# A change to a kernel

A Trainium2 kernel in raw Bass for eight cores. Each change is traced through the code before it is run; then its result is given, and at the end why.

## The inputs

From the reference program:

~~~python
D_MODEL = 1024
BATCH = 2
SEQ = 16384
DEPTH = 4
DEC_BATCH = 8
DEC_SEQ = 32
PAST_LEN = 4096
CHUNK = 64
D_MIX = D_MODEL
D_A = D_MIX // 2
N_A_HEADS = 4
A_HEAD_DIM = D_A // N_A_HEADS
GMLP_CHUNK = 128
D_B = D_MIX // 4
POOL_WINDOWS = (2, 4, 8, 16)
N_POOL_GROUPS = len(POOL_WINDOWS)
POOL_GROUP = D_B // N_POOL_GROUPS
POOL_HIST = max(POOL_WINDOWS) - 1
D_C = D_MIX - D_A - D_B
CONV_W = 3
CONV_HIST = CONV_W - 1
D_IN = 2 * D_A + D_B + 3 * D_C
D_FF = 11 * D_MODEL // 4
EPS = 1e-6
kernel_name = 'hybrid_stream_gmlp_pool_shortconv'
def setup_inputs(seed: int = 0) -> dict:
    key = jax.random.key(seed)
    ks = jax.random.split(key, 24)
    f32 = jnp.float32
    nrm = lambda k, s, sc: jax.random.normal(k, s, f32) * sc
    return {
        'x_prompt': nrm(ks[0], (BATCH, SEQ, D_MODEL), 1.0),
        'x_sample': nrm(ks[1], (DEC_BATCH, DEC_SEQ, D_MODEL), 1.0),
        'state_pool': nrm(ks[2], (DEPTH, DEC_BATCH, POOL_HIST, D_B), 1.0),
        'state_conv': nrm(ks[3], (DEPTH, DEC_BATCH, CONV_HIST, D_C), 1.0),
        'state_ffn_conv': nrm(ks[4], (DEPTH, DEC_BATCH, CONV_HIST, 2 * D_FF), 1.0),
        'norm1_g': 1.0 + nrm(ks[5], (DEPTH, D_MODEL), 0.02),
        'w_in': nrm(ks[6], (DEPTH, D_MODEL, D_IN), D_MODEL ** -0.5),
        'w_s': nrm(ks[7], (DEPTH, N_A_HEADS, GMLP_CHUNK, GMLP_CHUNK), 0.5 * GMLP_CHUNK ** -0.5),
        'b_s': 1.0 + nrm(ks[8], (DEPTH, N_A_HEADS, GMLP_CHUNK), 0.1),
        'w_pool': nrm(ks[9], (DEPTH, N_POOL_GROUPS, POOL_GROUP, POOL_GROUP), POOL_GROUP ** -0.5),
        'pool_scale': 1.0 + nrm(ks[10], (DEPTH, D_B), 0.1),
        'w_conv': nrm(ks[11], (DEPTH, CONV_W, D_C), CONV_W ** -0.5),
        'w_out': nrm(ks[12], (DEPTH, D_MIX, D_MODEL), D_MIX ** -0.5),
        'norm2_g': 1.0 + nrm(ks[13], (DEPTH, D_MODEL), 0.02),
        'w_up': nrm(ks[14], (DEPTH, D_MODEL, 2 * D_FF), D_MODEL ** -0.5),
        'w_fconv': nrm(ks[15], (DEPTH, CONV_W, 2 * D_FF), CONV_W ** -0.5),
        'b_fconv': nrm(ks[16], (DEPTH, 2 * D_FF), 0.02),
        'w_down': nrm(ks[17], (DEPTH, D_FF, D_MODEL), D_FF ** -0.5),
        'final_g': 1.0 + nrm(ks[18], (D_MODEL,), 0.02),
    }
~~~

## The kernel

This version passes the check below. Parts that the changes do not touch are left out, as marked.

~~~python
import numpy as np
import concourse.bass as bass
import concourse.mybir as mybir
from concourse.bass_utils import run_bass_kernel_spmd
F32 = mybir.dt.float32
BF16 = mybir.dt.bfloat16
F16 = mybir.dt.float16
ALU = mybir.AluOpType
AF = mybir.ActivationFunctionType
D = 1024
KC = 8
DEPTH = 4
DFF = 2816
NJ = 22
NCH = 44
# ... lines 16 to 19 left out
HALO = 384
# ... lines 21 to 31 left out
LC = SHIFT + GAP + SAMP
BSW = 128 + LC
# ... lines 34 to 38 left out
O_WF = O_WCV + DEPTH * 2 * 3
O_BF = O_WF + DEPTH * NCH * 3
# ... lines 41 to 46 left out
class Tile:
    def __init__(self, idx, tok0, T, cut, last, out=None):
# ... lines 49 to 62 left out
        self.first = idx == 0
        self.last = last
        self.nreal = T - (GAP + SAMP if last else 0)
        self.px = PX if last else 0
        self.xn = "x%d" % (idx % 2)
    def units(self, start, cut):
# ... lines 69 to 74 left out
def make_tiles():
    ts = [Tile(0, 0, 1024, (576, 640, 704, 704), False, out=(128, 256, 384, 384))]
    for i in range(1, 4):
        ts.append(Tile(i, 1024 + 896 * (i - 1), 896, (448,) * DEPTH, False))
    t0 = 1024 + 896 * 3
    ts.append(Tile(4, t0, NTOK - t0 + GAP + SAMP, (410,) * DEPTH, True))
    return ts
class Count:
    def __init__(self, step=1):
        self.handle, self.step, self.n, self.at, self.was = None, step, 0, {}, {}
    def inc(self, *key):
        self.n += self.step
        self.at[key] = self.n
        return self.handle, self.step
    def also(self, *key):
        self.at[key] = self.n
    def again(self, handle):
        self.handle, self.n, self.was, self.at = handle, 0, self.at, {}
class Queue:
# ... lines 94 to 96 left out
    def wait_ge(self, count, *key):
        if count.handle is None:
            return
        v = count.was[key]
        if self.seen.get(count, 0) < v:
            self.seen[count] = v
            self.e.wait_ge(count.handle, v)
# ... lines 104 to 106 left out
    def matmul(self, *a, **k):
        return self
    def activation(self, *a, **k):
        return self
# ... lines 111 to 122 left out
    def then_inc(self, *a):
        return self
# ... lines 125 to 143 left out
def build():
# ... lines 145 to 160 left out
    bs2_d = din("bs2", [128, DEPTH * BSW])
# ... lines 162 to 181 left out
    bs2 = sb("bs2_b", [128, DEPTH * BSW], BF16)
    wpool = sb("wpool_b", [128, DEPTH * 2, 128], BF16)
    ones_b = sb("ones_b", [128, 128], BF16)
# ... lines 185 to 220 left out
    T = TW
# ... lines 222 to 233 left out
    s_f = [[cv.skip([128, 2, FW], F32) for _ in range(NF)] for _ in range(2)]
# ... lines 235 to 237 left out
    cv.t = sb("union", [128, ub // 4], F32)
    u_b, vt, P, A1, A2, acc, Q, d_b = [cv.view(s) for s in (s_u, s_vt, s_P, s_A1, s_A2, s_acc, s_Q, s_d)]
    hid_t = cv.view(s_hid)
    at = [0]
    u_b, P, A1, A2, acc, Q, d_b, hid, ycat = [Cols(b_, at) for b_ in (u_b, P, A1, A2, acc, Q, d_b, hid_t, ycat_t)]
    fscr = [[cv.view(s) for s in r] for r in s_f]
    nq = [cv.t[:, nqo + i * SQW:nqo + (i + 1) * SQW] for i in range(6)]
    ycf = ycat_t[:].rearrange("p a b -> p (a b)").bitcast(F32)
    TN = max(t.T - t.cut[l] for t in tiles for l in range(DEPTH))
    N3, N4 = 7, 6
    hflat = h[:].rearrange("p a b -> p (a b)").bitcast(BF16)
    yflat = ycat_t[:].rearrange("p a b -> p (a b)")
    f0 = s_f[0][0][0] // 2
    fflat = cv.t[:].bitcast(BF16)[:, f0:z0 // 2]
    assert (NP + N3) * TN <= KC * (2 + TMAX) and (2 * NP - N3) * TN <= z0 // 2 - f0
    yq0 = NP * TN // 2
    assert (yq0 + 2 * YQW) <= KC * TW // 2
    def blocks(flat, at_, k, n):
        return flat[:, at_ * TN:(at_ + k) * TN].rearrange("p (a b) -> p a b", a=k)[:, :, 0:n]
    def sums(name, n):
        if name == "T1":
            return [(a, b_ - a, blocks(yflat, a, b_ - a, n)) for a, b_ in T1_AT.values()]
        if name == "T2":
            return [(0, NP, blocks(hflat, 0, NP, n))]
        if name == "T3":
            return [(0, N3, blocks(hflat, NP, N3, n)), (N3, NP - N3, blocks(fflat, 0, NP - N3, n))]
        return [(0, N4, blocks(fflat, NP - N3, N4, n)), (N4, NP - N4, blocks(fflat, NP - N3 + N4, NP - N4, n))]
    zq = cv.t[:, z0 // 4:z0 // 4 + 2 * YQW]
    yq = [zq[:, i * YQW:(i + 1) * YQW] for i in range(2)] + [ycf[:, yq0 + i * YQW:yq0 + (i + 1) * YQW] for i in range(2)]
    xflat = xbuf[1][:].rearrange("p a b -> p (a b)")
    ioff = [0]
    def ix(n, dt=F32):
        o = ioff[0]
        ioff[0] += n if dt == F32 else (n + 1) // 2
        assert ioff[0] <= KC * T1
        return xflat[:, o:o + n] if dt == F32 else xflat[:, o:ioff[0]].bitcast(BF16)[:, 0:n]
    wsTf = ix(DEPTH * 4 * 128).rearrange("p (a b) -> p a b", a=DEPTH * 4)
    maskt = ix(128)
    wsCf = ix(DEPTH * 4 * LC).rearrange("p (a b) -> p a b", a=DEPTH * 4)
    maskC = ix(LC)
    bsf = ix(DEPTH * BSW)
    bsh = ix(DEPTH * BSW, BF16)
    bsr = ix(DEPTH * BSW)
    sffn = ix(DEPTH * NCH * 2).rearrange("p (a b) -> p a b", b=2)
    ftmp = ix(DEPTH * NCH).rearrange("p (a b) -> p a b", b=1)
    dum = sb("dum", [128, 1], F32)
    accb = sb("accb", [128, 3, SQW], BF16)
# ... lines 285 to 290 stand in the diff
        return xbuf[t.idx % 2]
    def block_id(ti, l, i):
        return BLOCKS * (DEPTH * ti + l) + i
    def block_src(i):
        l, b = i // BLOCKS % DEPTH, i % BLOCKS
        if b < B_V:
            return w_in_d[l, b]
        if b < B_U:
            return w_v_d[l, b - B_V]
        if b < B_G:
            return w_in_d[l, 3 + b - B_U]
        if b == B_G:
            return w_in_d[l, 5]
        if b < B_UP:
            return w_out_d[l, b - B_O]
        if b < B_DN:
            return w_up_d[l, b - B_UP]
        return w_dn_d[l, b - B_DN, :, 0:ring_cols(b)]
    def ring_cols(b):
        if b < B_DN or (b - B_DN) % 3 < 2:
            return SLOT
        return 12 * 128
    def quadrants(ti, l, g, s_):
        pa, pb = SLOT_PAIRS[s_]
        w = ringv(block_id(ti, l, B_DN + 3 * g + s_))
        return [w[:, q * (pb - pa) * 128:(q + 1) * (pb - pa) * 128] for q in range(4)]
    def ringv(i):
        return ring[:, i % NSLOT, 0:ring_cols(i % BLOCKS)]
    def in_range(t, l, gi, s):
        if gi == 0:
            return (t.F[l] if s == 2 else t.Q[l]), t.cin[l]
        return t.cin[l], t.T
    def chunks(t, l):
        return [(a, min(128, t.T - a)) for a in range(t.V[l], t.T, 128)]
    def pieces(q0, q1):
        out = []
        a = q0
        while a < q1:
            cs = a // 128 * 128
            out.append((cs, a, min(cs + 128, q1)))
            a = out[-1][2]
# ... lines 332 to 337 stand in the diff
        m = t.D[l] + (t.T - t.D[l]) // 2
        return [(t.D[l], m), (m, t.T)]
    def ffn_items(t, l):
        out = []
        u = ffn_units(t, l)
        fs = 0
        for j0, j1, us in ((0, NFRONT, (0,)), (0, NFRONT, (1,)), (NFRONT, NJ - NBACK, (2,)),
                           (NJ - NBACK, NJ, (0,)), (NJ - NBACK, NJ, (1,))):
            for j in range(j0, j1):
                w = halves(t, l) if us[0] == 2 else [u[us[0]]]
                out.append((j, us[0], w, fs // 2 % NF, fs % 2))
                fs += len(w)
        return out
    def norm_cols(n):
        ti, l, kind, gi = n
        t = tiles[ti]
        if kind == 2:
            return mix_units(t, l)[gi]
        if l == DEPTH:
            return ffn_units(t, DEPTH - 1)[gi]
        if n[:3] == (0, 0, 1):
            r = t.nranges(0, 0) + t.nranges(0, 1)
            return (r[0], r[2], r[1])[gi]
        (a, e_), = t.nranges(l, gi)
        return a, e_
    def norm_gain(n):
        ti, l, kind, gi = n
        return O_FG if l == DEPTH else (O_G1 if kind == 1 else O_G2) + l * KC
    def order(n):
        if n[2] == 1 and n[1] > 0 and n[3] == 0:
            return [m for m, gi in DN_DONE if gi == 0]
        return list(range(KC))
    summed = {}
    for t in tiles:
        for l in range(DEPTH):
            own = [(t.idx, l, 2, 0), (t.idx, l, 2, 1)]
            if l == DEPTH - 1 and not t.last:
                own += [(t.idx + 1, 0, 1, 0), (t.idx + 1, 0, 1, 1)]
            for n in own + [(t.idx, l + 1, 1, 0), (t.idx, l + 1, 1, 1)]:
                summed[n] = len(summed) % 3
    def s_by(S, g):
        return g_s if S == "S1" and g < 2 else v_s
    def after(t, l):
        return t.idx, l + 1, 1
    def left_over(t, l):
        if l:
# ... lines 384 to 390 stand in the diff
    x_in = [Count(16) for _ in range(4)]
    x_act, x_low, cst_in, wp_in, misc_out, v_out = [Count(16) for _ in range(6)]
# ... lines 393 to 399 stand in the diff
    for nm, cs in (("ring", ring_in), ("xin", x_in), ("ini", ini), ("yout", y_out)):
        for i, c_ in enumerate(cs):
            counts["%s%d" % (nm, i)] = c_
    def pe_program(pe):
# ... lines 404 to 412 stand in the diff
            ps_use[key] = b
            return b
        def weights(i):
            pe.wait_ge(ring_in[i % NSLOT], i)
            return ringv(i)
        def norm_sum(n):
            c0, c1 = norm_cols(n)
            b = bank(("sum",) + n, (a_rs,) + n)
            pe.wait_ge(v_init, "ones")
            if n[:3] == (0, 0, 1):
                src = hid_t if n[3] == 0 else ycat_t
                off = norm_cols((0, 0, 1, 1))[1] - norm_cols((0, 0, 1, 1))[0] if n[3] == 2 else 0
                for k in range(KC):
                    pe.wait_ge(*((v_sq,) if n[3] == 0 and k % 2 else (a_sq,)), *n, k)
                    ins = pe.e.matmul(ps[:, b, 0:c1 - c0], ones_b[:], src[:, k, off:off + c1 - c0], start=k == 0, stop=k == KC - 1)
            else:
                pe.wait_ge(*((g_sq,) if n[1:3] == (0, 1) else (v_sq,)), *n, "sum")
                ins = pe.e.matmul(ps[:, b, 0:c1 - c0], ones_b[:], accb[:, summed[n], 0:c1 - c0], start=True, stop=True)
            ins.then_inc(*s_sum.inc(*n))
        def features(i, j, t, l, c0, c1, key, freed, done, gi, first=False):
            wv = weights(i).rearrange("p (t k m) -> p t k m", t=2, k=KC)
            b = bank(key, freed)
            n = (t.idx, l, 1, gi)
            for k in range(KC):
                pe.wait_ge(v_h, *n, k if first and not (t.last and gi) else "all")
                ins = pe.e.matmul(ps[:, b, 0:c1 - c0], wv[:, j, k, :], h[:, k, 2 + c0:2 + c1], start=k == 0, stop=k == KC - 1)
            ins.then_inc(*done)
        def v_chunk(t, l, c_):
            t0, L = c_
            i = block_id(t.idx, l, B_V)
            w0 = weights(i).rearrange("p (k m) -> p k m", k=4)
            w1 = weights(i + 1).rearrange("p (k m) -> p k m", k=4)
            key = (t.idx, l, "v", t0 // 128)
            b = bank(key, (a_in,) + key)
            if t.idx == 0 and l == 0 and t0 < 96:
                pe.wait_ge(v_h, 0, 0, 1, 2, "all")
            pe.wait_ge(v_h, t.idx, l, 1, 0, "all")
            if t0 + L > t.cin[l]:
                pe.wait_ge(v_h, t.idx, l, 1, 1, "all")
            for k in range(KC):
                ins = pe.e.matmul(ps[0:L, b, :], h[:, k, 2 + t0:2 + t0 + L], (w0, w1)[k // 4][:, k % 4, :], start=k == 0, stop=k == KC - 1)
            ins.then_inc(*s_in.inc(*key))
        def mixer(t, l):
            ti = t.idx
            T = t.T
            for gi in range(2):
                if gi == 1:
                    for c_ in chunks(t, l):
                        if c_[0] + c_[1] <= t.cin[l]:
                            v_chunk(t, l, c_)
                for x_, (s, j) in enumerate(IN_ORDER):
                    if gi == 0 and x_ == 2:
                        for n in left_over(t, l):
                            norm_sum(n)
                    if gi == 0 and x_ == 5 and not left_over(t, l):
                        norm_sum((0, 0, 1, 2))
                        norm_sum((0, 0, 1, 1))
                    c0, c1 = in_range(t, l, gi, s)
                    key = (ti, l, gi, s, j)
                    freed = (v_q, ti, l, gi, j) if s == 1 else (a_in,) + key
                    features(block_id(ti, l, s), j, t, l, c0, c1, key, freed, s_in.inc(*key), gi, x_ == 0)
            for c_ in chunks(t, l):
# ... lines 475 to 489 stand in the diff
                    i = 0
                    while i < len(pcs):
                        cs, a, e_ = pcs[i]
                        if cs + 128 > T:
                            pe.e.matmul(ps[:, b, a - q0:e_ - q0], ones_b[r0:r0 + 2, :], bs2[r0:r0 + 2, o_ + 128:o_ + 128 + LC],
                                        start=first_m, stop=False)
                            i += 1
                        elif a > cs or e_ < cs + 128:
                            pe.e.matmul(ps[:, b, a - q0:e_ - q0], ones_b[r0:r0 + 2, :], bs2[r0:r0 + 2, o_ + a - cs:o_ + e_ - cs],
                                        start=first_m, stop=False)
                            i += 1
                        else:
                            j_ = i
                            while j_ < len(pcs) and pcs[j_][0] + 128 <= min(T, q1):
                                j_ += 1
                            nchk = j_ - i
                            rhs = bs2[r0:r0 + 2, o_:o_ + 128]
                            bo = ps[:, b, a - q0:a - q0 + 128 * nchk]
                            if nchk > 1:
                                rhs = rhs.rearrange("p (c q) -> p c q", c=1).broadcast_to([2, nchk, 128])
                                bo = bo.rearrange("p (c q) -> p c q", c=nchk)
                            pe.e.matmul(bo, ones_b[r0:r0 + 2, :], rhs, start=first_m, stop=False)
                            i = j_
# ... lines 513 to 518 stand in the diff
                        if cs + 128 > T:
                            L, wm = T - cs, wsC
# ... lines 521 to 527 stand in the diff
                             s_mix.inc(ti, l, gi, 6 + j), 1)
                for j in range(2):
                    b = bank((ti, l, "p", gi, j), (a_mix, ti, l, gi, j))
                    pe.wait_ge(wp_in, "wp")
                    pe.wait_ge(v_d, ti, l, j)
                    pe.e.matmul(ps[:, b, 0:q1 - q0], wpool[:, l * 2 + j, :], d_b[:, j, q0:q1], start=True, stop=True).then_inc(
                        *s_mix.inc(ti, l, gi, 4 + j))
                if gi == 1:
                    norm_sum((ti, l, 2, 0))
                for m in range(KC):
                    wv = weights(block_id(ti, l, B_O + m // 2)).rearrange("p (t k m) -> p t k m", t=2, k=KC)
                    b = bank((ti, l, "o", m, gi), (v_x, ti, l, 2, m, gi))
                    for x_, k in enumerate((0, 1, 2, 3, 6, 7, 4, 5)):
                        if 4 <= k < 6:
                            pe.wait_ge(a_mix, ti, l, gi, k - 4)
                        else:
                            pe.wait_ge(v_mix, ti, l, gi, k)
                        ins = pe.e.matmul(ps[:, b, 0:q1 - q0], wv[:, m % 2, k, :], ycat[:, k, q0:q1], start=x_ == 0, stop=x_ == KC - 1)
                    ins.then_inc(*s_out.inc(ti, l, m, gi))
        def ffn(t, l):
            ti = t.idx
            for x_, (j, u, us, fi, fh) in enumerate(ffn_items(t, l)):
                wv = weights(block_id(ti, l, B_UP + j)).rearrange("p (k t m) -> p k t m", k=KC, t=2)
                n = us[0][1] - us[0][0]
                if u == 2 and turn[0] % 2:
                    turn[0] += 1
                for t_ in range(2):
                    for hf, (a, e_) in enumerate(us):
                        b = bank((ti, l, "up", j, u, t_, hf), (v_up, ti, l, j, u, t_))
                        if not t.first:
                            pe.wait_ge(a_hist, ti, l, "h")
                        for k in range(KC):
                            pe.wait_ge(v_h, ti, l, 2, min(u, 1), k if x_ == 0 and t_ == 0 else "all")
                            ins = pe.e.matmul(ps[:, b, 0:n + 2], wv[:, k, t_, :], h[:, k, a:e_ + 2], start=k == 0, stop=k == KC - 1)
                    ins.then_inc(*s_up.inc(ti, l, j, u, t_))
                if x_ == 0:
                    norm_sum((ti, l, 2, 1))
            units = ffn_units(t, l)
            nu = t.T - t.cut[l]
            ahead = l == DEPTH - 1 and not t.last
            def gate_of(k, gi):
                pe.wait_ge(g_gate, ti, l, k, 2 if NFRONT <= k < NJ - NBACK else gi)
            def product(name, g, pa=0, pb=NP):
                n = nu
                A, S, T_ = {"P1": (0, None, None), "P2": (1, None, None), "P3": (1, "S4", None), "P4": (3, None, "T4"),
                            "P5": (2, "S1", "T1"), "P6": (0, "S2", "T2"), "P7": (2, "S3", "T3")}[name]
                if name == "P3" and g == NG - 1:
                    A = 2
                fresh = name in ("P1", "P2", "P5") and pa == 0
                b_name = "dA" if name in ("P1", "P6", "P7", "P4") else "dB" if name in ("P5", "P3") else "dC"
                key = (ti, l, b_name, g)
                if fresh:
                    freed = {"dA": (v_x, ti, l, 1, 2 * g + 1, 1), "dB": (v_x, ti, l, 1, 2 * g, 0), "dC": (v_x, ti, l, 1, 2 * g, 1)}
                    ps_at[key] = bank(key, freed[b_name])
                b = ps_at[key]
# ... lines 583 to 585 left out
                for p in range(pa, pb):
# ... lines 587 to 592 left out
                    if T_:
                        i_ = [x for x, (a, k, _) in enumerate(sums(T_, n)) if a <= p < a + k][0]
# ... lines 595 to 597 left out
                    else:
                        k, gi = {"P1": (p, 1), "P2": (NP + p, 1), "P3": (NP + p, 0)}[name]
                        gate_of(k, gi)
                        rhs = hid[:, k, units[gi][0]:units[gi][1]]
                    ins = pe.e.matmul(ps[:, b, 0:n], w, rhs, start=fresh and p == 0, stop=p == NP - 1,
                                      skip_group_check=name in before)
# ... lines 604 to 608 left out
            def plain(m, gi):
                b = bank((ti, l, "d", m, gi), (v_x, ti, l, 1, m, gi))
                c0, c1 = units[gi]
                for k in range(NJ):
# ... lines 613 to 615 left out
                    ins = pe.e.matmul(ps[:, b, 0:c1 - c0], w[:, (c % 16) * 128:(c % 16 + 1) * 128], hid[:, k, c0:c1],
# ... lines 617 to 661 left out
    def act_program(act):
        turn = [0]
        holder = {}
        def copy(out, in_, done, func=AF.Copy, **kw):
            return act.e.activation(out=out, in_=in_, func=func, **kw).then_inc(*done)
        def rs(n):
# ... lines 668 to 671 left out
            copy(r, ps[:, ps_use.get(("sum",) + n, 0), 0:c1 - c0], a_rs.inc(*n, "ln"), AF.Ln, bias=C(O_EPS), scale=1.0 / D)
            act.wait_ge(a_rs, *n, "ln")
            copy(r, r, a_rs.inc(*n), AF.Exp, scale=-0.5)
        def square(n, p, src):
# ... lines 676 to 682 left out
            else:
                turn[0] += 1
                slot = 2 + turn[0] % (4 if n[2] == 2 else 2)
            own = (n[2], slot)
            if own in holder:
                act.wait_ge(*holder[own])
            holder[own] = ((g_sq,) + n + (p,)) if 0 < p < KC - 2 else (by,) + n + ("sum",)
            ps_use[("sq",) + n + (p,)] = slot
            act.wait_ge(*src)
            copy(bufs[slot][:, 0:c1 - c0], xap(t)[:, k, c0:c1], a_sq.inc(*n, p), AF.Square)
        def direct(n, buf, off, ks, src):
            c0, c1 = norm_cols(n)
            for k in ks:
                act.wait_ge(*src(k))
                copy(buf[:, k, off:off + c1 - c0], xap(tiles[0])[:, k, c0:c1], a_sq.inc(*n, k), AF.Square)
        def v_chunk(t, l, c_):
            t0, L = c_
            ci = t0 // 128
            key = (t.idx, l, "v", ci)
            b = ps_use.get(key, 0)
            act.wait_ge(s_in, *key)
            if t.last and L < 128:
                copy(vt[0:L, ci, :], ps[0:L, b, :], a_in.inc(*key, "vt"))
                if l:
                    act.wait_ge(v_out, l - 1)
                copy(vf[0:L, :], ps[0:L, b, :], a_in.inc(*key))
            else:
                copy(vt[0:L, ci, :], ps[0:L, b, :], a_in.inc(*key))
        def mixer(t, l):
# ... lines 712 to 717 left out
            else:
                act.wait_ge(v_init, "hist")
                act.wait_ge(s_sum, 0, 0, 1, 0)
            if ti:
                act.wait_ge(a_hist, ti - 1, l, "p")
            copy(P[:, :, F:F + 16], phist[:, l, :, :], a_hist.inc(ti, l, "P"))
            if not t.first:
                copy(h[:, :, 0:2], hhist[:, l, :, :], a_hist.inc(ti, l, "h"))
            for gi in range(2):
# ... lines 727 to 730 left out
                for x_, (s, j) in enumerate(IN_ORDER):
                    if gi == 0 and x_ == 2:
                        for n in left_over(t, l):
                            rs(n)
                        copy(Q[:, :, Q0:Q0 + 2], qhist[:, l, :, :], a_hist.inc(ti, l, "Q"))
                    if gi == 0 and x_ == 3 and not left_over(t, l):
                        direct((0, 0, 1, 2), ycat_t, norm_cols((0, 0, 1, 1))[1] - norm_cols((0, 0, 1, 1))[0], range(KC),
                               lambda k: (x_low, "x"))
                        direct((0, 0, 1, 1), ycat_t, 0, range(KC), lambda k: (x_in[1], 0, 1))
                    if gi == 0 and x_ == 5 and not left_over(t, l):
                        rs((0, 0, 1, 2))
                        rs((0, 0, 1, 1))
                    c0, c1 = in_range(t, l, gi, s)
                    key = (ti, l, gi, s, j)
                    b = ps_use.get(key, 0)
                    if s == 0:
                        act.wait_ge(s_in, *key)
                        copy(acc[:, j, c0:c1], ps[:, b, 0:c1 - c0], a_in.inc(*key))
                    elif s == 2:
                        act.wait_ge(s_in, *key)
                        if t.last and gi == 1:
                            copy(P[:, j, 16 + c0:16 + s0], ps[:, b, 0:s0 - c0], a_in.inc(*key, "p"))
                            copy(P[:, j, 16 + PX + s0:16 + PX + c1], ps[:, b, s0 - c0:c1 - c0], a_in.inc(*key))
                        else:
                            copy(P[:, j, 16 + c0:16 + c1], ps[:, b, 0:c1 - c0], a_in.inc(*key))
            if t.last:
                act.wait_ge(ini[6], "i")
                act.wait_ge(ini[7], "i")
                act.wait_ge(a_in, ti, l, 1, 2, 1)
                copy(P[:, :, s0 + PX:s0 + PX + 16], pso[:, l, 1, :, :], a_hist.inc(ti, l, "Ps"))
                act.wait_ge(v_q, ti, l, 1, 1)
                copy(Q[:, :, s0:s0 + 2], qso[:, l, 1, :, :], a_hist.inc(ti, l, "Qs"))
                act.wait_ge(a_hist, ti, l, "Qs")
            act.wait_ge(a_hist, ti, l, "Q")
            for j in range(2):
                act.wait_ge(v_q, ti, l, 1, j)
                copy(acc[:, j, M:T], Q[:, j, 2 + M:2 + T], a_conv.inc(ti, l, j), AF.Identity, scale=C(O_WCV + (l * 2 + j) * 3 + 2))
            if not t.last:
                copy(qhist[:, l, :, :], Q[:, :, T:T + 2], a_hist.inc(ti, l, "q"))
            else:
                e0 = TAIL0 - t.tok0
                copy(qso[:, l, 0, :, :], Q[:, :, e0:e0 + 2], a_hist.inc(ti, l, "q0"))
                copy(qso[:, l, 1, :, :], Q[:, :, T:T + 2], a_hist.inc(ti, l, "q"))
            act.wait_ge(a_in, ti, l, 1, 2, 1)
            if not t.last:
                copy(phist[:, l, :, :], P[:, :, T:T + 16], a_hist.inc(ti, l, "p"))
            else:
                act.wait_ge(a_hist, ti, l, "Ps")
                copy(pso[:, l, 0, :, :], P[:, :, e0:e0 + 16], a_hist.inc(ti, l, "p0"))
                copy(pso[:, l, 1, :, :], P[:, :, T + PX:T + PX + 16], a_hist.inc(ti, l, "p"))
            for c_ in chunks(t, l):
# ... lines 782 to 792 stand in the diff
                    copy(ycat[:, 4 + j, q0:q1], ps[:, ps_use.get((ti, l, "p", gi, j), 0), 0:q1 - q0], a_mix.inc(ti, l, gi, j),
                         AF.Identity, scale=C(O_PSC + l * 2 + j))
                if gi == 1:
# ... lines 796 to 801 stand in the diff
            ahead = [((ti + 1, 0, 1, i), k) for i in range(2) for k in range(KC)] if l == DEPTH - 1 and not t.last else []
            held = {}
            def silu(x_):
                j, u, us, fi, fh = items[x_]
                n = us[0][1] - us[0][0]
                buf = fscr[0][fi][:, fh:fh + len(us), 0:n]
                act.wait_ge(v_up, ti, l, j, u, 0)
                if t.last and u:
                    act.wait_ge(g_fix, l, j, u, 0)
                copy(buf, buf, a_gate.inc(ti, l, j, u), AF.Silu)
            for x_, (j, u, us, fi, fh) in enumerate(items):
                np_ = len(us)
                n = us[0][1] - us[0][0]
                if j == NFRONT and not t.last:
                    act.wait_ge(v_h, ti, l, 2, 1, "all")
                    copy(hhist[:, l, :, :], h[:, :, T:T + 2], a_hist.inc(ti, l, "keep"))
                for hf in range(np_):
                    if (fi, fh + hf) in held:
                        act.wait_ge(g_gate, *held[fi, fh + hf])
                    held[fi, fh + hf] = (ti, l, j, u)
                for t_ in range(2):
                    c = t_ * NJ + j
                    b = ps_use.get((ti, l, "up", j, u, t_, 0), 0)
                    act.wait_ge(s_up, ti, l, j, u, t_)
                    if t.last and u:
                        p1 = T - us[-1][0] + 2
                        w_ = T - (TAIL0 - t.tok0)
                        sv = ps[:, b + np_ - 1, p1 - 2 * w_:p1].rearrange("p (s w) -> p s w", w=w_)[:, :, w_ - 2:w_]
                        copy(upst[:, l, c, :, :], sv, a_up.inc(ti, l, j, u, t_, "state"))
                    copy(fscr[t_][fi][:, fh:fh + np_, 0:n], ps[:, b:b + np_, 2:n + 2], a_up.inc(ti, l, j, u, t_), AF.Identity,
                         bias=C(O_BF + l * NCH + c), scale=C(O_WF + (l * NCH + c) * 3 + 2))
                if x_ == 0:
                    rs((ti, l, 2, 1))
                else:
                    silu(x_ - 1)
                if u == 2 and ahead:
                    n_, k = ahead.pop(0)
                    square(n_, k, (x_in[(ti + 1) % 2 * 2 + n_[3]], ti + 1, n_[3]))
            silu(len(items) - 1)
            act.e.activation(out=dum[:], in_=C(O_EPS), func=AF.Ln).then_inc(*a_gate.inc(ti, l, "table"))
            ahead = l == DEPTH - 1 and not t.last
            if ahead:
                rs((ti + 1, 0, 1, 0))
                rs((ti + 1, 0, 1, 1))
            if t.last:
                act.wait_ge(v_out, l)
            for m, gi in DN_DONE:
# ... lines 849 to 863 left out
    def dve_program(dve):
# ... lines 865 to 868 left out
        def scale(n, ka, kb):
# ... lines 870 to 872 left out
            dve.wait_ge(a_rs, *n)
# ... lines 874 to 879 left out
            if kb == KC and n[1] < DEPTH:
                if t.last and c1 == t.T:
# ... lines 882 to 886 left out
        def tail(n):
            c0, c1 = norm_cols(n)
            bufs = nq if n[2] == 2 else yq
            p6, p7, p0 = [bufs[ps_use.get(("sq",) + n + (k,), 0)][:, 0:c1 - c0] for k in (6, 7, 0)]
            dve.wait_ge(a_sq, *n, 7)
# ... lines 892 to 895 left out
        def prep():
# ... lines 897 to 899 left out
            tt(wsT[:], wsTf, maskt.rearrange("p (a b) -> p a b", a=1).broadcast_to([128, nm, 128]), ALU.mult, v_prep.inc("ws"))
            tt(wsC[:], wsCf[0:LC], maskC[0:LC].rearrange("p (a b) -> p a b", a=1).broadcast_to([LC, nm, LC]), ALU.mult,
               v_prep.inc("wc"))
            dve.e.tensor_copy(out=bsh, in_=bsf).then_inc(*v_prep.inc("bh"))
            dve.wait_ge(v_prep, "bh")
            tt(bsr, bsf, bsh, ALU.subtract, v_prep.inc("br"))
            dve.wait_ge(v_prep, "br")
            dve.e.tensor_scalar(out=bsf, in0=bsh, scalar1=C(O_M01), scalar2=None, op0=ALU.mult).then_inc(*v_prep.inc("bm"))
            dve.wait_ge(v_prep, "bm")
            stt(bs2[:], bsr, C(O_M01 + 1), bsf, ALU.mult, ALU.add, v_prep.inc("mix"))
        def prep2():
# ... lines 911 to 913 left out
            tt(fix[:], sffn, wf[:, :, 0:1].broadcast_to([128, nn, 2]), ALU.mult, v_prep.inc("f0"))
            tt(ftmp, sffn[:, :, 1:2], wf[:, :, 1:2], ALU.mult, v_prep.inc("f1"))
            dve.wait_ge(v_prep, "f1")
            tt(fix[:, :, 0:1], fix[:, :, 0:1], ftmp, ALU.add, v_prep.inc("fix"))
        def add(t, l, kind, m, gi, c0, c1, src):
            x = xap(t)
            dve.wait_ge(s_out if kind == 2 else s_dn, t.idx, l, m, gi)
            b = ps_use.get((t.idx, l, src, m, gi), 0)
            tt(x[:, m, c0:c1], ps[:, b, 0:c1 - c0], x[:, m, c0:c1], ALU.add, v_x.inc(t.idx, l, kind, m, gi))
        def mixer(t, l):
# ... lines 924 to 926 left out
            units = mix_units(t, l)
            for gi in range(2):
# ... lines 929 to 934 left out
                if gi == 1 and t.first and l < 2:
                    (prep, prep2)[l]()
                c0, c1 = in_range(t, l, gi, 1)
                for j in range(2):
                    dve.wait_ge(s_in, ti, l, gi, 1, j)
                    dve.wait_ge(a_in, ti, l, gi, 0, j)
                    tt(Q[:, j, 2 + c0:2 + c1], ps[:, ps_use.get((ti, l, gi, 1, j), 0), 0:c1 - c0], acc[:, j, c0:c1], ALU.mult,
                       v_q.inc(ti, l, gi, j))
            for j in range(2):
                wc = O_WCV + (l * 2 + j) * 3
                dve.wait_ge(v_q, ti, l, 1, j)
                dve.wait_ge(a_conv, ti, l, j)
# ... lines 947 to 950 left out
            dve.wait_ge(a_hist, ti, l, "q")
            for j in range(2):
                for half in range(2):
                    src = A1 if half == 0 else A2
                    p0, p1 = half * 64, half * 64 + 64
                    for x_, (a, e_, o) in enumerate([(M, s0, 0), (s0, T, PX)] if t.last else [(M, T, 0)]):
                        stt(d_b[p0:p1, j, a:e_], src[p0:p1, j, 16 + o + a:16 + o + e_], cst[p0:p1, O_INVW + j:O_INVW + j + 1],
                            P[p0:p1, j, 16 + o + a:16 + o + e_], ALU.mult, ALU.subtract, v_d.inc(ti, l, j, half, x_))
                    if t.first:
                        a0 = 16 + HALO
                        dve.wait_ge(v_d, ti, l, j, half, 0)
                        tt(src[p0:p1, j, a0:a0 + 16], src[p0:p1, j, a0:a0 + 16],
                           cst[p0:p1, O_INVC + 16 * j:O_INVC + 16 * j + 16], ALU.mult, v_d.inc(ti, l, j, half, "cnt"))
                        dve.wait_ge(v_d, ti, l, j, half, "cnt")
                        tt(d_b[p0:p1, j, HALO:HALO + 16], src[p0:p1, j, a0:a0 + 16], P[p0:p1, j, a0:a0 + 16], ALU.subtract,
                           v_d.inc(ti, l, j, half, "own"))
                v_d.also(ti, l, j)
            for gi, (q0, q1) in enumerate(units):
                n = q1 - q0
                for hd in range(4):
                    dve.wait_ge(s_mix, ti, l, gi, hd)
                    dve.wait_ge(a_in, ti, l, "u", hd, gi)
                    tt(ycat[:, hd, q0:q1], ps[:, ps_use.get((ti, l, "mix", gi, hd), 0), 0:n], u_b[:, hd, q0:q1], ALU.mult,
                       v_mix.inc(ti, l, gi, hd))
                if t.last:
                    dve.wait_ge(v_out, l)
                for j in range(2):
                    dve.wait_ge(s_mix, ti, l, gi, 6 + j)
                    dve.wait_ge(v_conv, ti, l, j)
                    tt(ycat[:, 6 + j, q0:q1], ps[:, ps_use.get((ti, l, "g", gi, j), 0), 0:n], acc[:, j, q0:q1], ALU.mult,
# ... lines 981 to 983 left out
                for m in range(KC):
                    add(t, l, 2, m, gi, q0, q1, "o")
# ... lines 986 to 988 left out
        def ffn(t, l):
            ti, T = t.idx, t.T
            units = ffn_units(t, l)
            nu = T - t.cut[l]
            B12, B11 = [hid_t[:, 0:NP, c0 - t.base:c1 - t.base] for c0, c1 in units]
            B22, B21 = [hid_t[:, NP:NJ, c0 - t.base:c1 - t.base] for c0, c1 in units]
            def gates_of(k, gi):
                dve.wait_ge(g_gate, ti, l, k, 2 if NFRONT <= k < NJ - NBACK else gi)
            for x_, (j, u, us, fi, fh) in enumerate(ffn_items(t, l)):
                np_ = len(us)
                n = us[0][1] - us[0][0]
                for t_ in range(2):
                    c = t_ * NJ + j
                    wo = O_WF + (l * NCH + c) * 3
                    b = ps_use.get((ti, l, "up", j, u, t_, 0), 0)
                    buf = fscr[t_][fi][:, fh:fh + np_, 0:n]
                    dve.wait_ge(a_up, ti, l, j, u, t_)
                    stt(buf, ps[:, b:b + np_, 1:n + 1], C(wo + 1), buf, ALU.mult, ALU.add, v_up.inc(ti, l, j, u, t_, 1))
                    dve.wait_ge(v_up, ti, l, j, u, t_, 1)
                    stt(buf, ps[:, b:b + np_, 0:n], C(wo), buf, ALU.mult, ALU.add, v_up.inc(ti, l, j, u, t_))
# ... lines 1009 to 1018 left out
            ahead = l == DEPTH - 1 and not t.last
# ... lines 1020 to 1039 left out
            def part(name, g, m, gi, bank_of, before=None):
# ... lines 1041 to 1043 left out
                c0, c1 = units[gi]
                b = ps_use.get((ti, l, bank_of, g), 0)
# ... lines 1046 to 1048 left out
                tt(x[:, m, c0:c1], ps[:, b, 0:c1 - c0], x[:, m, c0:c1], ALU.add, done)
# ... lines 1050 to 1067 left out
            if not t.last:
                dve.wait_ge(a_hist, ti, l, "keep")
# ... lines 1070 to 1107 left out
            add(t, l, 1, 6, 0, units[0][0], units[0][1], "d")
# ... lines 1109 to 1111 left out
            add(t, l, 1, 7, 0, units[0][0], units[0][1], "d")
# ... lines 1113 to 1117 left out
            if t.first and l < DEPTH - 1 and t.V[l + 1] < HALO:
                a0 = t.V[l + 1]
                dve.wait_ge(v_x, ti, l, 1, 5, 0)
                dve.wait_ge(a_sq, *after(t, l), 0, KC - 1)
# ... lines 1122 to 1126 left out
            if ahead:
                scale((ti + 1, 0, 1, 1), 0, KC)
                add(t, l, 1, 6, 1, units[1][0], units[1][1], "d")
                add(t, l, 1, 7, 1, units[1][0], units[1][1], "d")
                tail(after(t, l) + (0,))
            else:
                scale(after(t, l) + (0,), 0, 4)
                add(t, l, 1, 6, 1, units[1][0], units[1][1], "d")
                scale(after(t, l) + (0,), 4, KC)
                add(t, l, 1, 7, 1, units[1][0], units[1][1], "d")
            tail(after(t, l) + (1,))
        dve.e.memset(phist[:], 0.0).then_inc(*v_init.inc("p"))
        dve.e.memset(qhist[:], 0.0).then_inc(*v_init.inc("q"))
        dve.e.memset(hhist[:], 0.0).then_inc(*v_init.inc("hist"))
        dve.e.memset(ones_b[:], 1.0).then_inc(*v_init.inc("ones"))
# ... lines 1142 to 1154 left out
    def pool_program(pool):
# ... lines 1156 to 1163 left out
        def sum_square(n, k):
            if 0 < k < KC - 2:
                c0, c1 = norm_cols(n)
                bufs = nq if n[2] == 2 else yq
                s_, p = [bufs[ps_use.get(("sq",) + n + (i,), 0)][:, 0:c1 - c0] for i in (k, 0)]
                pool.wait_ge(a_sq, *n, k)
# ... lines 1170 to 1172 left out
        def tail(n):
            c0, c1 = norm_cols(n)
            p6, p7, p0 = [yq[ps_use.get(("sq",) + n + (k,), 0)][:, 0:c1 - c0] for k in (6, 7, 0)]
            pool.wait_ge(a_sq, *n, 7)
# ... lines 1177 to 1179 left out
        def mixer(t, l):
# ... lines 1181 to 1184 left out
            pool.wait_ge(a_hist, ti, l, "P")
            pool.wait_ge(a_in, ti, l, 1, 2, 1)
            if t.last:
                pool.wait_ge(a_hist, ti, l, "Ps")
# ... lines 1189 to 1199 left out
            for gi in range(2):
                if gi == 1:
                    refill(block_id(ti, l, B_G), (s_mix, ti, l, 1, 7))
# ... lines 1203 to 1206 left out
        def ffn(t, l):
            ti, T = t.idx, t.T
            items = ffn_items(t, l)
            ahead = [((ti + 1, 0, 1, i), k) for i in range(2) for k in range(KC)] if l == DEPTH - 1 and not t.last else []
            def gate(x_):
# ... lines 1212 to 1214 left out
                pool.wait_ge(a_gate, ti, l, j, u)
                pool.wait_ge(v_up, ti, l, j, u, 1)
                if t.last and u:
# ... lines 1218 to 1226 left out
            for x_, (j, u, us, fi, fh) in enumerate(items):
# ... lines 1228 to 1234 left out
                if t.last and u:
                    a0 = T - SAMP - us[-1][0]
                    pool.wait_ge(v_prep, "fix")
# ... lines 1238 to 1275 left out
    def sp_program(sp):
        stored = [0]
        def store(dst, src):
            i = stored[0]
            stored[0] += 1
            sp.e.dma_start(out=dst, in_=src).then_inc(*y_out[i % 4].inc(i // 4))
        def stores(n):
# ... lines 1283 to 1285 left out
            a, e_ = max(c0, HALO if t.first else 0), min(c1, t.nreal)
            o0 = t.tok0 + a - HALO
            step = 2 if t.last and n[3] == 1 else KC
            for k in range(0, KC, step):
                sp.wait_ge(v_h, *n, k + step - 1)
                store(yT_d[:, k:k + step, o0:o0 + e_ - a], x[:, k:k + step, a:e_])
# ... lines 1292 to 1297 left out
        def load_x(t):
            stored_all()
            if t.idx == 1:
                sp.wait_ge(v_prep, "fix")
# ... lines 1302 to 1313 left out
        for i, (dst, src) in enumerate([
                (wsTf, wsT_d), (maskt, mask_d), (wsCf[0:LC], wsC_d), (maskC[0:LC], maskC_d), (bsf, bs2_d), (sffn, sffn_d),
                (pso[:, :, 1, :, :], spool_d), (qso[:, :, 1, :, :], sconv_d)]):
            sp.e.dma_start(out=dst, in_=src).then_inc(*ini[i].inc("i"))
        for t in tiles:
            at[0] = t.base
            for l in range(DEPTH):
                if l == 0 and t.idx:
                    stores((t.idx - 1, DEPTH, 1, 1))
                if l == 2 and not t.last:
                    load_x(tiles[t.idx + 1])
                if t.last:
                    L = t.T % 128
                    sp.wait_ge(a_in, t.idx, l, "v", t.T // 128)
                    sp.e.dma_start(out=o_v[:, l, :], in_=vf[L - SAMP:L, :]).then_inc(*v_out.inc(l))
# ... lines 1329 to 1331 left out
        sp.wait_ge(a_hist, tl, DEPTH - 1, "p")
        sp.wait_ge(a_up, tl, DEPTH - 1, NJ - 1, 1, 1)
# ... lines 1334 to 1342 left out
    with ExitStack() as es:
        for nm, c_ in counts.items():
            c_.again(es.enter_context(nc.semaphore(nm)))
        block = es.enter_context(nc.Block())
        @block.sync
        def _(e):
            sp_program(Queue(e))
        @block.gpsimd
        def _(e):
            pool_program(Queue(e))
        @block.tensor
        def _(e):
            pe_program(Queue(e))
        @block.scalar
        def _(e):
            act_program(Queue(e))
        @block.vector
        def _(e):
# ... lines 1361 to 1367 left out
def prep_shared(inp):
# ... lines 1369 to 1407 left out
    bsl = np.zeros((128, DEPTH, BSW), np.float32)
    for hd in range(4):
        for r in range(2):
            p = 32 * hd + r
            bsl[p, :, 0:128] = bs[:, hd]
            bsl[p, :, 128:128 + SHIFT] = bs[:, hd, 0:SHIFT]
            bsl[p, :, 128 + s0:] = bs[:, hd, 0:SAMP]
    sh["bs2"] = bsl.reshape(128, DEPTH * BSW)
# ... lines 1416 to 1446 left out
def run(inp):
# ... lines 1448 to 1459 left out
    for c in range(8):
# ... lines 1461 to 1475 left out
        in_maps.append(m)
# ... lines 1477 to 1505 left out
~~~

## The check

Each version is built for the chip and then run in the instruction-level simulator with its race detector on. The run must end, and the outputs must be finite and agree with the reference within bounds. A version can fail by a data race, a semaphore race, a deadlock, NaN or inf, wrong values, a read of memory that it has not written, or a refusal by the build. The simulator fills memory that was never written with NaN and refuses most reads of bytes that still belong to an earlier tile.

## Change 1, to the kernel above

~~~diff
--- before.py
+++ after.py
@@ -285,6 +285,7 @@
     vf = ycf[0:LC, KC * TW // 2 - 512:KC * TW // 2]
     ps = nc.alloc_psum_tensor("ps", [128, 8, 512], F32)
     ps_use = {}
+    ps_before = {}
     def C(off, n=1):
         return cst[:, off:off + n]
     def xap(t):
@@ -332,6 +333,8 @@
         return out
     def mix_units(t, l):
         return [(t.M[l], t.cut[l]), (t.cut[l], t.T)]
+    def filled(t, gi):
+        return not t.first and not (t.last and gi)
     def ffn_units(t, l):
         return [(t.D[l], t.cut[l]), (t.cut[l], t.T)]
     def halves(t, l):
@@ -384,7 +387,7 @@
             return [(t.idx, l, 1, 1)]
         return [] if t.first else [(t.idx - 1, DEPTH, 1, 0), (t.idx - 1, DEPTH, 1, 1)]
     s_in, s_mix, s_out, s_sum, s_up, s_dn = [Count() for _ in range(6)]
-    a_hist, a_in, a_conv, a_mix, a_sq, a_rs, a_up, a_gate = [Count() for _ in range(8)]
+    a_hist, a_in, a_conv, a_mix, a_sq, a_rs, a_up, a_gate, a_fill = [Count() for _ in range(9)]
     v_init, v_prep, v_q, v_conv, v_d, v_mix, v_x, v_sq, v_h, v_up, v_t, v_s = [Count() for _ in range(12)]
     g_box, g_sq, g_fix, g_gate, g_s = [Count() for _ in range(5)]
     ring_in = [Count(16) for _ in range(NSLOT)]
@@ -393,7 +396,7 @@
     ini = [Count(16) for _ in range(8)]
     y_out = [Count(16) for _ in range(4)]
     counts = dict(s_in=s_in, s_mix=s_mix, s_out=s_out, s_sum=s_sum, s_up=s_up, s_dn=s_dn, a_hist=a_hist, a_in=a_in,
-                  a_conv=a_conv, a_mix=a_mix, a_sq=a_sq, a_rs=a_rs, a_up=a_up, a_gate=a_gate, v_init=v_init,
+                  a_conv=a_conv, a_mix=a_mix, a_sq=a_sq, a_rs=a_rs, a_up=a_up, a_gate=a_gate, a_fill=a_fill, v_init=v_init,
                   v_prep=v_prep, v_q=v_q, v_conv=v_conv, v_d=v_d, v_mix=v_mix, v_x=v_x, v_sq=v_sq, v_h=v_h, v_up=v_up, v_t=v_t,
                   v_s=v_s, g_s=g_s, g_box=g_box, g_sq=g_sq, g_fix=g_fix, g_gate=g_gate, x_act=x_act, x_low=x_low, cst_in=cst_in,
                   wp_in=wp_in, misc_out=misc_out, v_out=v_out)
@@ -404,9 +407,13 @@
         turn = [0]
         holder = {}
         ps_at = {}
+        kept = []
         def bank(key, freed):
+            if turn[0] % 8 in kept:
+                turn[0] += 1
             b = turn[0] % 8
             turn[0] += 1
+            ps_before[key] = holder.get(b)
             if b in holder:
                 pe.wait_ge(*holder[b])
             holder[b] = freed
@@ -475,15 +482,29 @@
                 if c_[0] + c_[1] > t.cin[l]:
                     v_chunk(t, l, c_)
             units = mix_units(t, l)
+            if filled(t, 0):
+                last = 1 if filled(t, 1) else 0
+                bb = bank((ti, l, "bias"), (a_fill, ti, l, last, 3))
+                kept.append(bb)
             for m in range(4):
+                if filled(t, 0):
+                    pe.wait_ge(v_prep, "mix")
+                    if m:
+                        pe.wait_ge(s_mix, ti, l, "bias", m - 1)
+                    pe.e.matmul(ps[:, bb, 128 * m:128 * m + 128], ones_b[32 * m:32 * m + 2, :],
+                                bs2[32 * m:32 * m + 2, l * BSW:l * BSW + 128], start=True, stop=True).then_inc(
+                        *s_mix.inc(ti, l, "bias", m))
                 for gi, (c0, c1) in enumerate(units):
                     key = (ti, l, "u", m, gi)
                     features(block_id(ti, l, B_U + m // 2), m % 2, t, l, c0, c1, key, (a_in,) + key, s_in.inc(*key), 1)
             for gi, (q0, q1) in enumerate(units):
                 pcs = pieces(q0, q1)
                 banks = [bank((ti, l, "mix", gi, hd), (v_mix, ti, l, gi, hd)) for hd in range(4)]
+                fill = filled(t, gi)
+                if fill and (gi or not filled(t, 1)):
+                    kept.clear()
                 pe.wait_ge(v_prep, "mix")
-                for hd in range(4):
+                for hd in range(0 if fill else 4):
                     r0, o_ = 32 * hd, l * BSW
                     b = banks[hd]
                     first_m = True
@@ -513,6 +534,8 @@
                         first_m = False
                 for hd in range(4):
                     b = banks[hd]
+                    if fill:
+                        pe.wait_ge(a_fill, ti, l, gi, hd)
                     for pi, (cs, a, e_) in enumerate(pcs):
                         ci = cs // 128
                         pe.wait_ge(a_in, ti, l, "v", ci)
@@ -521,7 +544,8 @@
                         else:
                             L, wm = 128, wsT
                         ins = pe.e.matmul(ps[:, b, a - q0:e_ - q0], vt[0:L, ci, hd * 128:(hd + 1) * 128],
-                                          wm[0:L, l * 4 + hd, a - cs:e_ - cs], start=False, stop=pi == len(pcs) - 1)
+                                          wm[0:L, l * 4 + hd, a - cs:e_ - cs], start=False, stop=pi == len(pcs) - 1,
+                                          skip_group_check=fill)
                     ins.then_inc(*s_mix.inc(ti, l, gi, hd))
                 for j in range(2):
                     features(block_id(ti, l, B_G), j, t, l, q0, q1, (ti, l, "g", gi, j), (v_mix, ti, l, gi, 6 + j),
@@ -782,11 +806,33 @@
                 if c_[0] + c_[1] > t.cin[l]:
                     v_chunk(t, l, c_)
             units = mix_units(t, l)
+            def fill(gi, hd):
+                key = (ti, l, "mix", gi, hd)
+                b, bb = ps_use.get(key, 0), ps_use.get((ti, l, "bias"), 0)
+                q0, q1 = units[gi]
+                if ps_before.get(key):
+                    act.wait_ge(*ps_before[key])
+                act.wait_ge(s_mix, ti, l, "bias", hd)
+                i0, i1 = -(-q0 // 128) * 128, q1 // 128 * 128
+                src = ps[:, bb, 128 * hd:128 * hd + 128]
+                nc_ = (i1 - i0) // 128
+                if q0 < i0:
+                    act.e.activation(out=ps[:, b, 0:i0 - q0], in_=src[:, 128 - (i0 - q0):128], func=AF.Copy).then_inc(
+                        *a_fill.inc(ti, l, gi, hd))
+                if i1 < q1:
+                    act.e.activation(out=ps[:, b, i1 - q0:q1 - q0], in_=src[:, 0:q1 - i1], func=AF.Copy).then_inc(
+                        *a_fill.inc(ti, l, gi, hd))
+                act.e.activation(out=ps[:, b, i0 - q0:i1 - q0].rearrange("p (c q) -> p c q", c=nc_),
+                                 in_=src.rearrange("p (c q) -> p c q", c=1).broadcast_to([128, nc_, 128]), func=AF.Copy).then_inc(
+                    *a_fill.inc(ti, l, gi, hd))
             for m in range(4):
                 for gi, (c0, c1) in enumerate(units):
                     key = (ti, l, "u", m, gi)
                     act.wait_ge(s_in, *key)
                     copy(u_b[:, m, c0:c1], ps[:, ps_use.get(key, 0), 0:c1 - c0], a_in.inc(*key))
+                    if filled(t, 0) and m >= 2 and (m, gi) != (3, 1):
+                        for hd in {(2, 1): [0], (3, 0): [1, 2, 3]}.get((m, gi), []):
+                            fill(0, hd)
             for gi, (q0, q1) in enumerate(units):
                 for j in range(2):
                     act.wait_ge(s_mix, ti, l, gi, 4 + j)
@@ -796,6 +842,8 @@
                     rs((ti, l, 2, 0))
                 for m in range(KC):
                     square((ti, l, 2, gi), m, (v_x, ti, l, 2, m, gi))
+                    if gi == 0 and m >= 4 and filled(t, 1):
+                        fill(1, m - 4)
         def ffn(t, l):
             ti, T = t.idx, t.T
             items = ffn_items(t, l)
~~~

### Trace

1. The hunks, in order.
 - `ps_before = {}`: a build-time map from bank key to the previous holder's release.
 - `filled(t, gi)`: false for tile 0, and false for gi 1 of the last tile.
 - `a_fill`: a new Count, also entered in `counts`.
 - `bank()`: skips banks in `kept` and records `ps_before`.
 - PE mixer: a bank `bb` under key "bias". Four 128-column matmuls write it, one before each `m` of the u features.
 - PE mix groups: the bias matmuls are dropped when `fill` is true. The groups then wait on `a_fill`, still with `start=False`.
 - ACT: `fill` copies bias from `bb` into the mix banks. It is called in the u loop for gi 0 and in the square loop for gi 1.

2. Names. `ps_use` and `ps_before` are keyed in `bank()`, and `was` carries counts from an earlier pass. `a_fill` gets a handle through `counts`. A fill may increment two or three times, and `self.at[key] = self.n` keeps the last value, so `pe.wait_ge(a_fill, ti, l, gi, hd)` covers every piece. Closed.

3. Bank rotation for gi 0, middle tile. Let `bb` be bank x. The eight u keys take x+1..x+7, and then (3,1) skips x and lands on x+1. Mix hd 0..3 take x+2..x+5, which held u (0,1), (1,0), (1,1), (2,0). `ps_before` for these is the `a_in` of those u keys. `fill(0,0)` runs after ACT copied (2,1), and fills 1..3 run after (3,0), so each awaited copy was issued earlier on ACT. No cycle, and no ACT write lands on an unread u bank.

4. Do the mix matmuls add, or overwrite the bias? The Trainium skill's PSUM page says ScalarE writes leave the written bits alone and that a matmul without the first flag adds only where a bit is set. The bits therefore come from the previous holder's columns.
 - Middle tile: cut 448 and T 896. Strassen's products need `cut - D` equal to `T - cut`, which gives D = 0; the line defining M is left out, but M lies between 0 and D. Both u widths are 448, and the mix needs 448.
 - Last tile: cut 410, and the same equality with D = 0 gives T = 820, so widths are 410 and 410.
 - All 128 partitions were written by those u groups.
 The bits are set and the bias is kept.

5. gi 1, middle tile. With x still kept, the seven latest users are the o groups m = 1..7 of gi 0, so hd 0..3 take the banks of m = 1..4, each written 448 columns wide with `start=k == 0` style flags. `fill(1, m - 4)` runs at m = 4..7 and waits on `v_x` of m = 1..4, which is earlier than the `v_x` the square just awaited. PE finished all of gi 0's o work before reaching gi 1. The fills cannot deadlock, and the bits are again set.

6. Fill geometry.
 - 0..448: i0 = 0, i1 = 384, three whole copies, then columns 384..448 from `src[:, 0:64]`.
 - 448..896: i0 = 512, i1 = 896, the first 64 columns from `src[:, 64:128]`, then three whole copies.
 - Last tile, 0..410: three copies plus 26 columns.
 Every column is covered. ScalarE may read and write PSUM at fp32, so the operands are legal.

7. Release of `bb`. Its holder is `(a_fill, ti, l, last, 3)`, with last = 1 for middle tiles and 0 for the last tile. `kept.clear()` comes after the mix banks of that same gi are taken. A later user waits until the final fill has read `bb`. The pairing step `turn[0] % 2` in the FFN runs with `kept` empty. Closed.

8. Reduced rotation. p j = 0 follows u (3,1), and p j = 1 takes mix hd 0's bank, released by `v_mix`. DVE reaches that after `s_mix` hd 0 and the u copies, neither of which needs p. The o banks wait on v_mix, a_mix or an earlier v_x. No loop of waits appears.

9. Who touches `bb` while it is being built? PE writes it four times: `ps[:, bb, 128 * m:128 * m + 128]`, `start=True`, before the u features of each m. PE's wait for m = 3 is `pe.wait_ge(s_mix, ti, l, "bias", m - 1)`, its own bias 2. ACT reads it in `fill(gi, hd)` behind `act.wait_ge(s_mix, ti, l, "bias", hd)`.
 - `fill(0, 0)` is called after the copy of u (2,1). Its waits are bias 0, u (0,1)'s release, and before those `s_in` for (2,1).
 - On PE, the order is features (2,0), features (2,1), bias 3, features (3,0).
 - So ACT knows that PE has passed (2,1), and nothing after it. Is bias 3 ordered with this read?
 PE does not wait for any `a_fill` before bias 3, and ACT does not wait for bias 3 before `fill(0, 0)`. The bank waits PE takes between them release u banks, not this read. Columns 384..512 of `bb` are written by PE while columns 0..128 of the same bank, on the same four quadrants, may be read by ACT.

10. Does disjointness of the columns save it? The PSUM page in the Trainium skill says two engines on one bank and quadrant collide at any address, including a TensorE write against a ScalarE read of disjoint columns. The start flag also acts on the whole 2 KiB bank. The copy of (2,1) probably delays ACT past the short bias 3, but that is timing, not a wait. The pair stays unordered in every filled tile and layer.

11. Do the other fills share this? Fills hd 1..3 follow `s_in` of (3,0), which PE issues after bias 3; matmuls complete in program order, so those reads are ordered. The gi 1 fills are later still. In the mix banks, PE's first matmul waits for that head's `a_fill`. Only `fill(0, 0)` is exposed.

12. Weighing. Values, written bits, geometry and slot release hold. The fault met is the unordered pair on `bb`: PE's bias 3 against ACT's `fill(0, 0)`, first in tile 1, layer 0. A detector that judges PSUM by bank should report it; one that compares only bytes would let the version through, since the ranges do not meet. The forecast is a race report on that bank.

Verdict before the run: it fails with a data race (chance of passing: 36 in 100).

### Result

The version failed with a data race.

~~~text
PsumBankConflict: PSUM bank conflict (core 0): Activation READ(ps) and the earlier PE WRITE(ps) both use PSUM bank 0, partitions 0-31, and nothing orders them: the earlier instruction is PE instruction #6026 and engine Activation is only synchronized with PE instructions through #6025.
Prior Instruction I-12828 :  PE Matmult out=[dt.float32@ps_set+384:[[4096, 128], [1, 128]]] in=[dt.bfloat16@bs2_b_set+69120:[[720, 2], [1, 128]], dt.bfloat16@ones_b_set+12288:[[128, 2], [1, 128]]] start_tensor_calc=True stop_tensor_calc=True tile_size=(32, 128) tile_position=(96, 0)  update:S[s_mix]++1
Current Instruction I-41913 : ACT Activation out=[dt.float32@ps_set+1408:[[4096, 128], [1, 64]]] in=[dt.float32@ps_set:[[4096, 128], [1, 64]], 0, 1, 0] func=ActivationFunctionType.Copy  update:S[a_fill]++1
~~~

## Trying a fix

Steps 9 and 10 found this. PE instruction #6026, bias 3 at `ps_set+384`, writes bank 0, which is `bb`; the ACT copy to `ps_set+1408` is the 64-column piece of `fill(0, 0)`, ordered only through #6025. The read must wait for bias 3.

~~~diff
--- before.py
+++ after.py
@@ -813,5 +813,5 @@
                 if ps_before.get(key):
                     act.wait_ge(*ps_before[key])
-                act.wait_ge(s_mix, ti, l, "bias", hd)
+                act.wait_ge(s_mix, ti, l, "bias", 3)
                 i0, i1 = -(-q0 // 128) * 128, q1 // 128 * 128
                 src = ps[:, bb, 128 * hd:128 * hd + 128]
~~~

Every read of `bb` now follows its last PE write, and the next holder already waits for the last `a_fill`. PE issues bias 3 right after features (2,1), waiting only for bias 2, so no cycle arises. Later `s_mix` increments follow in PE order, and no count changes. The remaining risk is a fault hidden behind tile 1's first fill, such as a written bit in a mix bank or the release of a bank in the shorter rotation; both recount cleanly. Chance of passing: 87 in 100.

The patched version passed the check.

The run confirms the edge: `act.wait_ge(s_mix, ti, l, "bias", 3)` puts every read of `bb` behind its last PE write, and the rest of the check passes too; the patched version was not run on a chip. The patch cures the fault and keeps the whole change. It gives up only a start of `fill(0, 0)` before bias 3. Calling that fill after the copy of u (3,0) would also supply the order.

## Why change 1 failed

The rule, from the message and the PSUM page: two engines on one bank and quadrant must be ordered, even at disjoint columns. Before the change PE wrote the bias straight into each mix bank, in its own queue order, and ACT neither read nor wrote it there. DVE read the bank behind that head's `s_mix`.

On a chip, an overlap would raise `PSUM_COLLISION` and could spoil the read. ACT's preceding copy makes overlap unlikely, but nothing forbids it (not run).

The trace in hindsight. The forecast before the first run was right. Steps 9 and 10 decided it. Step 9 has one false phrase: "The bank waits PE takes between them release u banks". No `bank()` call stands between features (2,1) and bias 3, and the earlier u calls, in x+1 to x+6, wait on holders from before the u loop. The finding does not depend on it.

Step 4 rested on left-out lines for M, D and the last tile's T. The 64-column piece at column 384 agrees with its 0..448 range in that fill. Step 3's placement, head 0 two banks after `bb`, is confirmed by banks 0 and 2. The doubt in step 12 is settled: the detector judges by bank. The patched version's pass agrees with the step's view that values, written bits, geometry and slot release hold.

To carry over. When one engine fills parts of a PSUM bank while another already reads finished parts, check that each write and each read on the same bank and quadrant are ordered, one way or the other. A wait for the write of the columns read does not order the read with a later write to that bank: either the reader waits for that write, or the writer waits for the read.
